# A change to a kernel

A Trainium2 kernel in raw Bass. Each change is traced through the code before it is run; then its result is given, and at the end why.

## The inputs

From the reference program:

~~~python
D_MODEL = 1024
BATCH = 1
SEQ = 256
DEPTH = 2
CHUNK = 64
N_A = DEPTH // 2
N_B = DEPTH - N_A
N_DENSE = (DEPTH + 1) // 2
N_MOE = DEPTH // 2
CONV_WIDTH = 31
HEAD_DIM = 64
N_HEADS = D_MODEL // HEAD_DIM
N_KV_HEADS = 4
GROUP = N_HEADS // N_KV_HEADS
WINDOW_CHUNKS = 2
NUM_BUCKETS = 32
MAX_DISTANCE = 128
D_FF = 2816
N_EXPERTS = 8
TOP_K = 2
D_FF_EXPERT = 3584
EPS = 1e-6
kernel_name = "yoco_conformer_swa_sink_moe"
_drawn_inputs = setup_inputs
def setup_inputs(seed: int = 0) -> dict:
    key = jax.random.key(seed)
    ks = jax.random.split(key, 32)
    f32 = jnp.float32
    def nrm(k, shape, fan_in):
        return jax.random.normal(k, shape, f32) * (fan_in ** -0.5)
    def gain(k, shape):
        return jnp.ones(shape, f32) + 0.01 * jax.random.normal(k, shape, f32)
    def small(k, shape, scale=0.01):
        return scale * jax.random.normal(k, shape, f32)
    D = D_MODEL
    return {
        "x": jax.random.normal(ks[0], (BATCH, SEQ, D), f32),
        "norm_mix_g": gain(ks[1], (DEPTH, D)),
        "norm_ffn_g": gain(ks[2], (DEPTH, D)),
        "conv_pw1_w": nrm(ks[3], (N_A, D, 2 * D), D),
        "conv_pw1_b": small(ks[4], (N_A, 2 * D)),
        "conv_dw_w": nrm(ks[5], (N_A, CONV_WIDTH, D), CONV_WIDTH),
        "conv_dw_b": small(ks[6], (N_A, D)),
        "conv_ln_g": gain(ks[7], (N_A, D)),
        "conv_ln_b": small(ks[8], (N_A, D)),
        "conv_pw2_w": nrm(ks[9], (N_A, D, D), D),
        "conv_pw2_b": small(ks[10], (N_A, D)),
        "kv_norm_g": gain(ks[11], (D,)),
        "w_k": nrm(ks[12], (D, N_KV_HEADS * HEAD_DIM), D),
        "w_v": nrm(ks[13], (D, N_KV_HEADS * HEAD_DIM), D),
        "w_q": nrm(ks[14], (N_B, D, N_HEADS * HEAD_DIM), D),
        "attn_sinks": small(ks[15], (N_B, N_HEADS), 0.5),
        "w_o": nrm(ks[16], (N_B, N_HEADS * HEAD_DIM, D), N_HEADS * HEAD_DIM),
        "rel_bias": small(ks[17], (NUM_BUCKETS, N_HEADS), 0.5),
        "ffd_w_gate": nrm(ks[18], (N_DENSE, D, D_FF), D),
        "ffd_w_up": nrm(ks[19], (N_DENSE, D, D_FF), D),
        "ffd_w_down": nrm(ks[20], (N_DENSE, D_FF, D), D_FF),
        "moe_router_w": nrm(ks[21], (N_MOE, D, N_EXPERTS), D),
        "moe_router_b": small(ks[22], (N_MOE, N_EXPERTS)),
        "moe_w_gate": nrm(ks[23], (N_MOE, N_EXPERTS, D, D_FF_EXPERT), D),
        "moe_w_up": nrm(ks[24], (N_MOE, N_EXPERTS, D, D_FF_EXPERT), D),
        "moe_w_down": nrm(ks[25], (N_MOE, N_EXPERTS, D_FF_EXPERT, D), D_FF_EXPERT),
        "final_norm_g": gain(ks[26], (D,)),
    }
def setup_inputs(seed=0):
    import zlib
    import numpy as np
    out = dict(_drawn_inputs(seed))
    spreads = {}
    factors = {'kv_norm_g': 8.0,
     'attn_sinks': 64.0,
     'final_norm_g': 31.468,
     'conv_ln_b': 2.895,
     'moe_router_b': 8.0}
    for name, (base, spread) in spreads.items():
        noise = np.random.default_rng([zlib.crc32(name.encode()), seed]).standard_normal(out[name].shape)
        drawn = base * np.exp(spread * noise) if base else spread * noise
        out[name] = __import__('jax').numpy.asarray(drawn.astype(out[name].dtype))
    for name, factor in factors.items():
        out[name] = (out[name] * factor).astype(out[name].dtype)
    return out
~~~

## The kernel

This version passes the check below. Parts that the changes do not touch are left out, as marked.

~~~python
import math
from contextlib import ExitStack
import numpy as np
import concourse.bass as bass
from concourse import mybir
P = 128
S = 256
D = 1024
TT = S // P
DC = D // P
HALF = 512
CONV = 31
# ... lines 13 to 42 left out
CV_MIX0, CV_MIX1, CV_FFN0, CV_FFN1, CV_KV, CV_PW1B, CV_DWB, CV_LNG, CV_LNB, CV_ROWS = (0, 8, 16, 24, 32, 40, 56, 64, 72,
# ... lines 44 to 51 left out
def spread(ap, dim, n):
    shape = list(ap.shape)
    shape[dim] = n
    return ap.broadcast_to(shape)
# ... lines 56 to 60 left out
def expert_units():
# ... lines 62 to 65 left out
    return [(kind, b, part) for kind, b in order for part in range(2)]
# ... lines 67 to 76 left out
def trunk(nc, x, norm_mix_g, norm_ffn_g, conv_pw1_w, conv_pw1_b, conv_dw_w, conv_dw_b, conv_ln_g,
# ... lines 78 to 81 left out
    with ctx:
        def sb(name, shape, dt=F32):
            return ctx.enter_context(nc.sbuf_tensor(name, shape, dt))
        def sem(name):
            return ctx.enter_context(nc.semaphore(name))
# ... lines 87 to 89 left out
        both = sb("both", [P, 2 * CHUNK + 2 * DC * S], F32R)
# ... lines 91 to 106 left out
        X = sb("X", [P, TT, D])
        R1 = sb("R1", [P, 2048])
        R2 = sb("R2", [P, DC * (S + CONV - 1)])
        R3 = sb("R3", [P, 3136])
        ident = sb("ident", [P, P])
        ones = sb("ones", [P, P])
        cv = sb("cv", [P, CV_ROWS])
# ... lines 114 to 131 left out
        PB = [ctx.enter_context(nc.psum_tensor(f"bank{b}", [P, HALF], F32)) for b in range(8)]
# ... lines 133 to 135 left out
        hT = R1[:, :].rearrange("p (k s) -> p k s", k=DC)
        hTb = both[:, CHUNK:CHUNK + 2 * DC * S].rearrange("p (k a s) -> p k a s", k=DC, a=2)
        hTh, hTl = hTb[:, :, 0, :], hTb[:, :, 1, :]
        upad = R2[:, :].rearrange("p (k s) -> p k s", k=DC)
        sq = R2[:, 0:2048].rearrange("p (k s) -> p k s", k=DC)
        dw = R3[:, 2816:3072].rearrange("p (k w) -> p k w", k=DC)
        rows = R3[:, 0:1024]
        pw2_bias = R3[:, 0:1024]
        cvrows = R3[0:CV_ROWS, 1024:1152]
        sig = R3[:, 1024:1536].rearrange("p (b s) -> p b s", b=2)
        vA = R3[:, 1536:1536 + DVE_CHUNKS * S].rearrange("p (k s) -> p k s", k=DVE_CHUNKS)
        vB = R1[:, 0:PE_CHUNKS * S].rearrange("p (k s) -> p k s", k=PE_CHUNKS)
        taps = prob[:, :, :, :, :].rearrange("p b t h k -> p (b t h) k")
        ln_std = R1[:, 1024:1280]
        ln_rstd = R1[:, 1280:1536]
        diag = R3[:, 2560:2816].rearrange("p (t c) -> p t c", t=TT)
        onehot = R3[0:BUCKETS, 1152:1152 + DELTAS]
        relb = R3[0:BUCKETS, 1344:1344 + HEADS]
        bias_rows = small[0:HEADS, 0:DELTAS]
        facth = ath[:, :, :].rearrange("p (c t) s -> p c (t s)", c=2)
        factl = atl[:, :, :].rearrange("p (c t) s -> p c (t s)", c=2)
        def fact_parts(i):
# ... lines 158 to 163 stand in the diff
        KTg = KT[:, CHUNK:].rearrange("p (j a s) -> p j a s", j=2, a=2)
        VB = R3[:, 1088:2112].rearrange("p (c d) -> p c d", c=4)
        probT = R1[:, :].rearrange("p (b t h q) -> p b t h q", b=2, t=TT, h=GROUP)
        softm = small[:, 0:192].rearrange("p (g v t h) -> p g v t h", g=KV_HEADS, v=6, t=TT)
        xgh = both[:, 2 * CHUNK + 2 * D:2 * CHUNK + 3 * D].rearrange("p (k s) -> p k s", k=DC)
# ... lines 169 to 172 left out
        act = R3[:, 0:512]
        iota = R3[:, 2816:3072]
        tri = R3[:, 2368:2496]
        iota_i = R3[:, 2112:2368].bitcast(I32)
# ... lines 177 to 207 left out
        stored = sem("stored")
        consts = sem("consts")
        cv_T = sem("cv_T")
        cv_ready = sem("cv_ready")
        squares = sem("squares")
# ... lines 213 to 219 stand in the diff
        glu_ready = sem("glu_ready")
        tap_act = sem("tap_act")
        tap_used = sem("tap_used")
        dwT = sem("dwT")
        v_ready = sem("v_ready")
# ... lines 225 to 232 left out
        x_upd = sem("x_upd")
# ... lines 234 to 236 left out
        fsum_ready = sem("fsum_ready")
# ... lines 238 to 293 left out
        h_high = sem("h_high")
        h_low = sem("h_low")
# ... lines 296 to 335 left out
        def tokens(ap, t):
            return ap[..., t * P:(t + 1) * P]
        def x_bank(t, half):
            return PB[2 * t + half]
        def xT_bank(k):
            return PB[4 + k // 2][:, (k % 2) * S:(k % 2 + 1) * S]
# ... lines 342 to 349 left out
        def _(sp):
# ... lines 351 to 357 left out
            for t in range(TT):
                sp.dma_start(X[:, t, :], x[0, t * P:(t + 1) * P, :]).then_inc(x_in[t], 16)
# ... lines 360 to 371 left out
            gate = ffd_w_gate[0].rearrange("(k p) f -> p k f", p=P)
            up = ffd_w_up[0].rearrange("(k p) f -> p k f", p=P)
            down = ffd_w_down[0].rearrange("(k p) f -> p k f", p=P)
            for n, (kind, i) in enumerate(dense_units()):
                if kind == "g":
                    load(U_FFD + n, gate[:, :, F_BLOCK * i:F_BLOCK * (i + 1)], 8)
                elif kind == "u":
# ... lines 379 to 392 left out
            def load_pass(i, e):
                for u, (kind, b, part) in enumerate(expert_units()):
# ... lines 395 to 414 left out
            sp.dma_start(gF, spread(final_norm_g.rearrange("(a d) -> a d", a=1), 0, P)).then_inc(gf_in, 16)
            for t in range(TT):
                for half in range(2):
                    cols = slice(half * HALF, (half + 1) * HALF)
                    sp.wait_ge(final_ready, 2 * t + half + 1)
                    sp.dma_start(out[0, t * P:(t + 1) * P, cols], X[:, t, cols]).then_inc(stored, 16)
            sp.wait_ge(stored, 16 * 2 * TT)
        @block.gpsimd
        def _(pool):
            pool.memset(ident[:, :], 0.0).then_inc(consts, 1)
            pool.memset(ones[:, :], 1.0 / D).then_inc(consts, 1)
            pool.memset(mhalf[:, :], -0.5).then_inc(consts, 1)
            pool.memset(eps[:, :], EPS).then_inc(consts, 1)
            pool.memset(upad[:, :, 0:CONV - 1], 0.0).then_inc(consts, 1)
            pool.wait_ge(consts, 5)
            pool.affine_select(out=ident[:, :], in_=ident[:, :], compare_op=ALU.not_equal, fill=1.0, base=0,
                               pattern=[[-1, P]], channel_multiplier=1).then_inc(consts, 1)
# ... lines 432 to 438 left out
            pool.dma_start(pw2_bias, spread(conv_pw2_b, 0, P)).then_inc(pw2b_in, 16)
            pool.dma_start(sinks[:, :], spread(attn_sinks, 0, P)).then_inc(late_in, 16)
            pool.dma_start(rb[:, :], spread(moe_router_b, 0, P)).then_inc(late_in, 16)
            pool.dma_start(rw[:, :, :], moe_router_w[0].rearrange("(k p) e -> p k e", p=P)).then_inc(router_in, 16)
            pool.dma_start(gB[:, :], spread(norm_ffn_g[1:2, :], 0, P)).then_inc(router_in, 16)
            pool.wait_ge(bias_row, 1)
            pool.dma_start(scratch, spread(small[0:HEADS, 0:DELTAS].rearrange("h (a d) -> h a d", a=1), 1, CHUNK))\
# ... lines 446 to 449 left out
            pool.memset(ones[:, :], 1.0).then_inc(consts, 1)
            for t in range(TT):
                root(2, t)
            pool.wait_ge(xT_done, 3 * 4)
            pool.iota(iota_i, pattern=[[1, S]], base=0, channel_multiplier=0).then_inc(consts, 1)
            pool.iota(slot_i[:, :], pattern=[[-P, 2]], base=0, channel_multiplier=1).then_inc(slot_count, 1)
            pool.memset(tri, 1.0).then_inc(consts, 1)
            pool.wait_ge(consts, 9)
            pool.affine_select(out=tri, in_=tri, compare_op=ALU.is_gt, fill=0.0, base=0,
                               pattern=[[1, P]], channel_multiplier=-1).then_inc(consts, 1)
# ... lines 460 to 475 left out
            for g in range(KV_HEADS):
                pool.wait_ge(rden_ready, g + 1)
                for t in range(TT):
                    pool.tensor_tensor(prob[:, g % 2, t], prob[:, g % 2, t],
                                       spread(softm[:, g, 5, t, :].rearrange("p (h a) -> p h a", a=1), 2, BAND),
                                       ALU.mult).then_inc(prob_ready, 1)
# ... lines 482 to 485 left out
            for t in range(TT):
                pool.wait_ge(x_upd, B_X + 2 * (t + 1))
                pool.tensor_tensor(hn[:, t, :], X[:, t, :], gB[:, :], ALU.mult).then_inc(hn_ready, 1)
                root(3, t)
            pool.wait_ge(gains_ready, 1)
            for t in range(TT):
                pool.tensor_scalar(first[:, t, :], first[:, t, :], g1[:, t:t + 1], None, ALU.mult)
                ins = pool.tensor_scalar(second[:, t, :], second[:, t, :], g2[:, t:t + 1], None, ALU.mult)
# ... lines 494 to 500 left out
            for t in range(TT):
                pool.tensor_scalar(hn[:, t, :], hn[:, t, :], rstd[:, 3, t:t + 1], None, ALU.mult).then_inc(hn_scaled, 1)
# ... lines 503 to 505 left out
            for t, part in enumerate((0, 1, 0)):
                pool.dma_start(sum_rows[t * P:(t + 1) * P, :], X[:, part, :]).then_inc(sums_begun, 16)
# ... lines 508 to 526 left out
            for t in range(TT):
                pool.dma_start(X[:, t, :], sum_rows[t * P:(t + 1) * P, :]).then_inc(x_back[t], 16)
# ... lines 529 to 531 left out
        def _(sa):
            vectors = [(CV_MIX0, norm_mix_g.rearrange("l (k p) -> (l k) p", p=P)),
                       (CV_FFN0, norm_ffn_g.rearrange("l (k p) -> (l k) p", p=P)),
# ... lines 535 to 541 left out
            def norm_square(n, t, junk):
                if n == 0:
                    sa.wait_ge(x_in[t], 16)
                else:
                    sa.wait_ge(x_upd, 4 * (n - 1) + 2 * (t + 1))
                sa.activation(junk[:, t * D:(t + 1) * D], X[:, t, :], ACT.Square,
                              accum_out=ss[:, n, t:t + 1]).then_inc(squares, 1)
            def norm_squares(n, junk):
                for t in range(TT):
                    norm_square(n, t, junk)
            def norm_out(n, dst, gain):
                for k in (0, 1, 4, 5):
                    sa.wait_ge(xT_done, 4 * n + k // 2 + 1)
                    sa.mul(dst[:, k, :], xT_bank(k), cv[:, gain + k:gain + k + 1]).then_inc(hT_act, 1)
            norm_squares(0, R1)
# ... lines 557 to 559 left out
            def make_taps(some):
                for m, (c, w) in some:
                    if m >= DIAGS:
                        sa.wait_ge(tap_used, m - DIAGS + 1)
                    sa.mul(taps[:, m % DIAGS, :], ident[:, :], dw[:, c, w:w + 1]).then_inc(tap_act, 1)
            for c in range(DC):
# ... lines 566 to 568 left out
                elif c == 4:
# ... lines 570 to 573 left out
                sa.activation(sig[:, c % 2, :], PB[2 + c // 2 % 2][:, (c % 2) * S:(c % 2 + 1) * S], ACT.Sigmoid,
                              bias=cv[:, CV_PW1B + DC + c:CV_PW1B + DC + c + 1]).then_inc(sig_ready, 1)
            def taps_to(c):
                return SHARED_TAPS + CONV * (c - DVE_CHUNKS)
            def conv_out(c):
                sa.wait_ge(tap_used, taps_to(c))
                sa.activation(v_chunk(c), PB[4 + c - DVE_CHUNKS][:, 0:S], ACT.Identity,
                              bias=cv[:, CV_DWB + c:CV_DWB + c + 1]).then_inc(v_act, 1)
# ... lines 582 to 589 left out
            for t in range(TT):
                for part, (lo, hi) in enumerate(((0, DVE_CHUNKS), (DVE_CHUNKS, DC))):
                    sa.wait_ge(vc_ready, 2 * t + part + 1)
                    sa.activation(tokens(sq[:, lo:hi, :], t), tokens(vA if part == 0 else vB, t),
# ... lines 594 to 599 left out
            for t in range(TT):
                for c in range(DC):
                    sa.wait_ge(vn_ready, 2 * t + (1 if c < DVE_CHUNKS else 2))
                    sa.activation(tokens(sq[:, c, :], t), tokens(v_chunk(c), t), ACT.Silu,
                                  bias=cv[:, CV_LNB + c:CV_LNB + c + 1],
                                  scale=cv[:, CV_LNG + c:CV_LNG + c + 1]).then_inc(s_ready, 1)
            def high_parts(n, later=0):
                for h in range(2):
                    if n >= U_MOE or half_no(n, h) >= SPLITS:
                        sa.wait_ge(halves_used, later * PASS_HALVES + (half_no(n, h) - SPLITS + 1))
                    if h == 0:
                        landed(sa, n, later)
                    sa.copy(wh[:, place(n, h), :], ring_half(n, h)).then_inc(wh_ready, 1)
            def norm_high(n, dst, gain):
# ... lines 614 to 619 stand in the diff
                sa.wait_ge(fact_ready, i + 1)
# ... lines 621 to 628 stand in the diff
                    sa.wait_ge(fact_ready, i - 1)
# ... lines 630 to 636 stand in the diff
                    sa.copy(frest[:, i % 2, 1, c, :], PB[6 + c][:, S:]).then_inc(frest_ready, 1)
                if 0 < i < FB - 1:
                    high_parts(dense_at["g", i + 1])
                fact_high(i)
                if i + 1 < FB:
                    high_parts(dense_at["u", i + 1])
            high_parts(dense_at["d", FB - 1])
            high_parts(U_KV)
            norm_squares(2, R1)
            norm_high(2, hTh, CV_KV)
# ... lines 647 to 653 stand in the diff
            for a in range(2):
                sa.copy(KTg[64 * a:64 * a + 64, :, 1, :],
                        PB[0][64:128, :].rearrange("p (j s) -> p j s", j=2)).then_inc(k_evicted, 1)
            sa.wait_ge(v_evicted, 3)
            sa.copy(VB[:, 1:4:2, :], PB[1][:, :].rearrange("p (c d) -> p c d", c=2)).then_inc(v_evicted, 1)
            high_parts(U_Q + 1)
            def queries(g):
                product_done(sa, U_Q + g)
                sa.mul(QT[:, 2 * g:2 * g + 2, :], q_bank(g)[:, :], HD ** -0.5).then_inc(q_ready, 1)
# ... lines 663 to 670 left out
            def probs_T(g):
                for t in range(TT):
                    sa.wait_ge(pT_done, TT * g + t + 1)
                    sa.copy(probT[:, g % 2, t], PB[own_bank(g) + t][:, :]).then_inc(pT_act, 1)
# ... lines 675 to 693 left out
            def router_in_T(t):
                sa.wait_ge(hrT_done, t + 1)
                sa.copy(tokens(hrT[:, 0:4, :], t), PB[4 + 2 * t][:, :].rearrange("p (k s) -> p k s", k=4))\
                    .then_inc(hrT_act, 1)
            def token_high(t):
                sa.wait_ge(hn_ready, t + 1)
                sa.wait_ge(rstd_ready, 3 * TT + t + 1)
                sa.mul(hnh[:, t, :], hn[:, t, :], rstd[:, 3, t:t + 1]).then_inc(hnh_ready, 1)
            norm_square(3, 0, R1)
            router_in_T(0)
            norm_square(3, 1, R1)
# ... lines 705 to 710 left out
            def take_rows():
                for half in range(2):
                    sa.wait_ge(rows_done, half + 1)
                    sa.copy(xg_rows[:, half * HALF:(half + 1) * HALF], PB[5 + half][:, :]).then_inc(rows_ready, 1)
            def take_xg(i):
                for q in range(2):
                    sa.wait_ge(gathered, 2 * i + q + 1)
                    sa.copy(xgh[:, 4 * q:4 * q + 4, :], PB[5 + q][:, :].rearrange("p (k s) -> p k s", k=4))\
                        .then_inc(xgh_ready, 1)
            def split_high(i, kind, b):
                for part in range(2):
                    high_parts(expert_at[kind, b, part], i)
# ... lines 723 to 725 left out
            def act_high(i, b):
                sa.wait_ge(actT_done, i * EB + (b + 1))
                sa.copy(ath[:, :, :], PB[2][:, :].rearrange("p (j s) -> p j s", j=4)).then_inc(ath_ready, 1)
            def expert_pass(i, last):
# ... lines 730 to 736 left out
                sa.copy(gate_now[:, :], slot_sums[:, 2:3]).then_inc(gate_moved, 1)
                if last:
                    sa.wait_ge(place_done, 1)
                    sa.copy(placeT[:, :], PB[7][:, 0:S]).then_inc(place_ready, 1)
# ... lines 741 to 754 left out
                for half in range(2):
                    cols = slice(half * HALF, (half + 1) * HALF)
                    if last:
                        sa.mul(yh[:, cols], PB[3 + half][:, :], gate_now[:, 0:1]).then_inc(y_high, 1)
                    else:
                        sa.mul(y_rows[:, cols], PB[3 + half][:, :], gate_now[:, 0:1]).then_inc(y_ready, 1)
# ... lines 761 to 772 left out
            for t in range(TT):
                sa.wait_ge(x_final, t + 1)
                sa.activation(R1[:, t * D:(t + 1) * D], X[:, t, :], ACT.Square,
                              accum_out=ss[:, 4, t:t + 1]).then_inc(squares, 1)
        @block.tensor
        def _(pe):
            used = [0]
            def consume(ins):
                used[0] += 1
                ins.then_inc(units_used, 1)
            def keep_busy(bank, n):
                for _ in range(n):
                    pe.matmul(PB[bank][:, 0:P], ident[:, :], ident[:, :], start=True, stop=True)
            pe.wait_ge(consts, 6)
# ... lines 787 to 792 stand in the diff
                    for k in range(DC):
                        mm = pe.matmul(xT_bank(k)[:, t * P:(t + 1) * P], X[:, t, k * P:(k + 1) * P], diag[:, t, :],
                                       start=True, stop=True)
                        if t == TT - 1 and k % 2:
                            mm.then_inc(xT_done, 1)
            def h_ready(n, k):
                pe.wait_ge(hT_dve if k // 2 % 2 else hT_act, 4 * n + k // 4 * 2 + k % 2 + 1)
            norm_T(0)
            pe.wait_ge(taps_in, 32)
            for c in range(DC):
                mm = pe.transpose(PB[3][:, 32 * c:32 * c + CONV], rows[32:32 + CONV, c * P:(c + 1) * P],
                                  ident[32:32 + CONV, 32:32 + CONV])
# ... lines 805 to 824 left out
            def add_to_mean(chunks):
                for c in chunks:
# ... lines 827 to 830 left out
                    mm = pe.matmul(PB[7][:, 0:S], ones[:, :], v_chunk(c), start=(c == 0), stop=(c == DC - 1))
# ... lines 832 to 844 left out
            keep_busy(1, 10)
            for t in range(TT):
                for c in range(DC):
                    pe.wait_ge(sq_ready, 2 * t + (1 if c < DVE_CHUNKS else 2))
                    mm = pe.matmul(PB[3 - t][:, 0:P], ones[:, :], tokens(sq[:, c, :], t), start=(c == 0),
                                   stop=(c == DC - 1))
                mm.then_inc(var_done, 1)
# ... lines 852 to 857 stand in the diff
                    w = slot(U_PW2 + k // 2).rearrange("p (k f) -> p k f", k=2)
                    for half in range(2):
                        mm = pe.matmul(x_bank(t, half)[:, :], tokens(sq[:, k, :], t),
                                       w[:, k % 2, half * HALF:(half + 1) * HALF], start=(k == 0),
                                       stop=(k == DC - 1))
                    if t == TT - 1 and k % 2:
# ... lines 864 to 870 stand in the diff
                return mm
            def parts(n, h, cols):
                return wh[:, place(n, h), cols], wl[:, place(n, h), cols]
            def column_product(n, banks, act_parts, ready):
                for h in range(2):
# ... lines 876 to 884 left out
            def row_product(n, banks, act_parts, first, last):
# ... lines 886 to 888 left out
                for h, t in order:
# ... lines 890 to 898 left out
                    elif last and h == 1:
                        mm.then_inc(tile_done, 1)
            def wide_product(n, banks, ready):
                for h in range(2):
                    split_done(pe, n, h)
                    for q in range(4):
                        k = 4 * h + q
                        ready(k)
                        for c in range(2):
                            wide, narrow = parts(n, h, slice(q * S + c * P, q * S + (c + 1) * P))
                            pe.matmul(banks[c][:, :], wide, hTb[:, k, :, :].rearrange("p a s -> p (a s)"),
# ... lines 910 to 925 stand in the diff
                if i == 0:
                    pe.wait_ge(x_upd, A_X)
                row_product(dense_at["d", i], x_bank, fact_parts(i), i == 0, i == FB - 1)
            dense_in(0)
            for i in range(1, FB):
                dense_in(i)
                dense_out(i - 1)
            dense_out(FB - 1)
# ... lines 934 to 940 stand in the diff
                    if t == 0 and k % 4 == 0:
                        split_done(pe, U_KV + 1, k // 4)
                    mm = three_passes(PB[1][:, t * S:(t + 1) * S], (tokens(hTh[:, k, :], t), tokens(hTl[:, k, :], t)),
                                      parts(U_KV + 1, k // 4, slice(k % 4 * S, (k % 4 + 1) * S)),
                                      k == 0, k == DC - 1)
            mm.then_inc(halves_used, 2)
            def query_product(g):
                if g >= 2:
                    pe.wait_ge(q_ready, g - 1)
                elif g == 1:
# ... lines 951 to 972 left out
            def values(g):
                for t in range(TT):
                    pe.wait_ge(prob_ready, TT * g + t + 1)
                    for r in range(GROUP):
                        mm = pe.transpose(PB[own_bank(g) + t][:, r * P:(r + 1) * P], prob[:, g % 2, t, r, :], ident[:, :])
# ... lines 978 to 989 left out
            def out_product(j):
# ... lines 991 to 994 left out
                row_product(U_O + j, x_bank, (hTh[:, 2 * j:2 * j + 2, :], hTl[:, 2 * j:2 * j + 2, :]), j == 0,
# ... lines 996 to 1012 left out
            for t in range(TT):
                pe.wait_ge(x_upd, B_X + 2 * (t + 1))
                for k in range(DC):
                    mm = pe.transpose(PB[4 + 2 * t + k // 4][:, k % 4 * P:(k % 4 + 1) * P], X[:, t, k * P:(k + 1) * P],
                                      ident[:, :])
                mm.then_inc(hrT_done, 1)
                if t == 0:
                    keep_busy(0, 3)
# ... lines 1021 to 1028 left out
            keep_busy(3, 11)
            pe.wait_ge(mask_ready, 1)
            pe.wait_ge(consts, 10)
            pe.matmul(PB[2][:, 0:E], tri, mask[:, 0, :], start=True, stop=True)
            pe.matmul(PB[2][:, E:2 * E], tri, mask[:, 1, :], start=True, stop=False)
            pe.matmul(PB[2][:, E:2 * E], ones[:, :], mask[:, 0, :], start=False, stop=True).then_inc(rank_done, 1)
            pe.matmul(PB[3][:, 0:E], ones[:, :], mask[:, 0, :], start=True, stop=False)
            pe.matmul(PB[3][:, 0:E], ones[:, :], mask[:, 1, :], start=False, stop=True).then_inc(counts_done, 1)
            keep_busy(7, 4)
# ... lines 1038 to 1053 left out
            def gather_T(i, begun):
                for q in range(2):
                    begun(q)
                    for k in range(4):
                        ch = (4 * q + k) * P
                        mm = pe.transpose(PB[5 + q][:, k * P:(k + 1) * P], xg_rows[:, ch:ch + P], ident[:, :])
                    mm.then_inc(gathered, 1)
            def expert_in(i, kind, b):
                bank = PB[0 if kind == "g" else 1]
                if b:
                    pe.wait_ge(sil_ready if kind == "g" else act_ready, i * EB + b)
                for part in range(2):
                    n = expert_at[kind, b, part]
                    if kind == "g" and b == 0:
# ... lines 1068 to 1100 left out
            def transpose_act(i, b):
                pe.wait_ge(act_ready, i * EB + (b + 1))
                for j in range(4):
                    mm = pe.transpose(PB[2][:, j * P:(j + 1) * P], act[:, j * P:(j + 1) * P], ident[:, :])
# ... lines 1105 to 1114 left out
            def expert_pass(i, last):
                if last:
                    for t in range(TT):
                        mm = pe.transpose(PB[7][:, t * P:(t + 1) * P], pick[:, t, :].bitcast(F32), ident[:, :])
# ... lines 1119 to 1155 left out
        def _(ve):
            chain = [0]
            def link(ins):
                chain[0] += 1
                ins.then_inc(dve, 1)
                ve.wait_ge(dve, chain[0])
            def mean_square(n, t):
                ve.wait_ge(squares, TT * n + t + 1)
                ve.tensor_scalar(ms[:, n, t:t + 1], ss[:, n, t:t + 1], 1.0 / D, EPS, ALU.mult, ALU.add)\
                    .then_inc(ms_ready, 1)
            def root_done(n, t):
                ve.wait_ge(rstd_ready, TT * n + t + 1)
            def scale_diag(n, t):
                root_done(n, t)
                ve.tensor_scalar(diag[:, t, :], ident[:, :], rstd[:, n, t:t + 1], None, ALU.mult)\
                    .then_inc(diag_ready, 1)
            def norm_out(n, dst, gain):
                for k in (2, 3, 6, 7):
                    ve.wait_ge(xT_done, 4 * n + k // 2 + 1)
                    ve.tensor_scalar(dst[:, k, :], xT_bank(k), cv[:, gain + k:gain + k + 1], None, ALU.mult)\
                        .then_inc(hT_dve, 1)
            def add_mix(n, t):
                if t == 0:
                    ve.wait_ge(tile_done, n)
                else:
                    product_done(ve, (U_FFD, U_KV, U_MOE)[n - 1] - 1)
                for half in range(2):
                    xs = X[:, t, half * HALF:(half + 1) * HALF]
                    ve.tensor_tensor(xs, x_bank(t, half)[:, :], xs, ALU.add).then_inc(x_upd, 1)
            mean_square(0, 0)
            mean_square(0, 1)
            ve.wait_ge(cv_T, 1)
            ve.tensor_copy(cv[:, :], PB[0][:, 0:CV_ROWS]).then_inc(cv_ready, 1)
            ve.wait_ge(consts, 6)
            scale_diag(0, 0)
            scale_diag(0, 1)
# ... lines 1192 to 1199 left out
            ve.wait_ge(xT_done, 4)
            for t in range(TT):
                ve.tensor_tensor(X[:, t, :], X[:, t, :], pw2_bias, ALU.add).then_inc(x_biased, 1)
            ve.wait_ge(cv_ready, 2)
            def glu(c):
                ve.wait_ge(sig_ready, c + 1)
                ve.scalar_tensor_tensor(out=upad[:, c, CONV - 1:], in0=PB[c // 2 % 2][:, (c % 2) * S:(c % 2 + 1) * S],
                                        scalar=cv[:, CV_PW1B + c:CV_PW1B + c + 1], in1=sig[:, c % 2, :],
                                        op0=ALU.add, op1=ALU.mult).then_inc(glu_ready, 1)
            def conv_tap(c, w):
                v = v_chunk(c)
                if w == 0:
                    ins = ve.tensor_scalar(v, upad[:, c, 0:S], dw[:, c, 0:1], cv[:, CV_DWB + c:CV_DWB + c + 1],
                                           ALU.mult, ALU.add)
                else:
                    ins = ve.scalar_tensor_tensor(out=v, in0=upad[:, c, w:w + S], scalar=dw[:, c, w:w + 1], in1=v,
                                                  op0=ALU.mult, op1=ALU.add)
# ... lines 1217 to 1222 left out
            for m, (c, w) in enumerate(vector_taps()):
# ... lines 1224 to 1227 left out
                elif c == DVE_CHUNKS and w == SHARED_TAPS:
# ... lines 1229 to 1239 left out
            for t in range(TT):
                mean = tokens(PB[7], t).rearrange("p (a s) -> p a s", a=1)
                ve.tensor_tensor(tokens(vA, t), tokens(vA, t), spread(mean, 1, DVE_CHUNKS), ALU.subtract)\
                    .then_inc(vc_ready, 1)
                ve.tensor_tensor(tokens(vB, t), tokens(vB, t), spread(mean, 1, PE_CHUNKS), ALU.subtract)\
                    .then_inc(vc_ready, 1)
            for t in range(TT):
                ve.wait_ge(std_ready, t + 1)
                link(ve.reciprocal(tokens(ln_rstd, t), tokens(ln_std, t)))
                r = tokens(ln_rstd, t).rearrange("p (a s) -> p a s", a=1)
                ve.wait_ge(vc_ready, 2 * t + 2)
                ve.tensor_tensor(tokens(vA, t), tokens(vA, t), spread(r, 1, DVE_CHUNKS), ALU.mult)\
                    .then_inc(vn_ready, 1)
                ve.tensor_tensor(tokens(vB, t), tokens(vB, t), spread(r, 1, PE_CHUNKS), ALU.mult)\
                    .then_inc(vn_ready, 1)
            def low_parts(n, later=0):
                for h in range(2):
                    ve.wait_ge(wh_ready, later * PASS_HALVES + (half_no(n, h) + 1))
                    ve.tensor_tensor(wl[:, place(n, h), :], ring_half(n, h), wh[:, place(n, h), :].bitcast(F32),
                                     ALU.subtract).then_inc(wl_ready, 1)
            norm_parts = [0]
            def norm_low(high_part, low_part, gain):
                for k in range(DC):
                    if k % 2 == 0:
                        norm_parts[0] += 2
                        ve.wait_ge(h_high, norm_parts[0])
                    ve.scalar_tensor_tensor(out=low_part[:, k, :], in0=xT_bank(k), scalar=cv[:, gain + k:gain + k + 1],
                                            in1=high_part[:, k, :].bitcast(F32), op0=ALU.mult,
                                            op1=ALU.subtract).then_inc(h_low, 1)
            ve.wait_ge(router_in, 32)
            ve.tensor_tensor(rw[:, :, :], rw[:, :, :],
                             spread(cv[:, CV_FFN1:CV_FFN1 + DC].rearrange("p (k a) -> p k a", a=1), 2, E),
                             ALU.mult).then_inc(rwg_ready, 1)
            ve.wait_ge(late_in, 32)
            ve.tensor_scalar(nsinks[:, :], sinks[:, :], -1.0, None, ALU.mult).then_inc(nsinks_ready, 1)
# ... lines 1275 to 1285 stand in the diff
                    ve.wait_ge(frest_ready, 4 * i + c + 1)
# ... lines 1287 to 1297 stand in the diff
                                 ALU.mult).then_inc(fact_ready, 1)
                if 0 < i < FB - 1:
                    low_parts(dense_at["g", i + 1])
                ve.wait_ge(facth_ready, i + 1)
                ve.tensor_tensor(fact_parts(i)[1], fact[:, i % 2], fact_parts(i)[0].bitcast(F32), ALU.subtract)\
                    .then_inc(factl_ready, 1)
# ... lines 1304 to 1307 left out
            for t in range(TT):
                add_mix(2, t)
                mean_square(2, t)
                scale_diag(2, t)
            norm_low(hTh, hTl, CV_KV)
            low_parts(U_KV + 1)
            for k in range(DC):
                if k % 2 == 0:
                    ve.wait_ge(q_high, k + 2)
                ve.scalar_tensor_tensor(out=ql[:, k, :], in0=xT_bank(k), scalar=cv[:, CV_MIX1 + k:CV_MIX1 + k + 1],
                                        in1=qh[:, k, :].bitcast(F32), op0=ALU.mult, op1=ALU.subtract)\
# ... lines 1319 to 1332 left out
            ve.wait_ge(consts, 8)
            ve.wait_ge(slot_count, 1)
            link(ve.tensor_copy(slot_no[:, :], slot_i[:, :]))
            link(ve.tensor_scalar(spare_row[:, :], slot_no[:, 0:1], float(S), None, ALU.add))
            link(ve.memset(token_cols[:, :, 1:2], 1.0))
            for t in range(TT):
                link(ve.tensor_scalar(token_cols[:, t, 0:1], slot_no[:, 0:1], float(t * P - S), None, ALU.add))
            link(ve.tensor_scalar(slot_no[:, 1:2], slot_no[:, 0:1], -1.0, None, ALU.mult))
            link(ve.tensor_copy(iota, iota_i))
            link(ve.memset(tabf, 0.0))
            link(ve.tensor_copy(tabf[:, 0:E], iota[:, 0:E]))
            link(ve.memset(tabf[:, 16 + E:16 + MAX_PASSES], float(P)))
            def softmax_front(g):
# ... lines 1346 to 1355 left out
                link(ve.tensor_reduce(softm[:, g, 0], prob[:, g % 2], AX.X, ALU.max))
                nsk = spread(nsinks[:, GROUP * g:GROUP * g + GROUP].rearrange("p (a h) -> p a h", a=1), 1, TT)
                sk = spread(sinks[:, GROUP * g:GROUP * g + GROUP].rearrange("p (a h) -> p a h", a=1), 1, TT)
                ve.scalar_tensor_tensor(out=softm[:, g, 1], in0=softm[:, g, 0], scalar=-1.0, in1=nsk, op0=ALU.mult,
# ... lines 1360 to 1362 left out
            def softmax_sum(g):
                ve.wait_ge(exp_done, g + 1)
                link(ve.tensor_tensor(softm[:, g, 3], softm[:, g, 3], softm[:, g, 4], ALU.add))
                ve.reciprocal(softm[:, g, 5], softm[:, g, 3]).then_inc(rden_ready, 1)
            def heads_out(g):
                ve.wait_ge(pv_done, g + 1)
                o = PB[own_bank(g)][:, :].rearrange("p (t j q) -> p t j q", t=TT, j=2)
                hi = hTh[:, 2 * g:2 * g + 2, :].rearrange("p j (t q) -> p t j q", t=TT)
                lo = hTl[:, 2 * g:2 * g + 2, :].rearrange("p j (t q) -> p t j q", t=TT)
                ve.tensor_copy(hi, o).then_inc(oh_ready, 1)
                ve.wait_ge(oh_ready, g + 1)
                ve.tensor_tensor(lo, o, hi.bitcast(F32), ALU.subtract).then_inc(o_ready, 1)
# ... lines 1375 to 1392 left out
            add_mix(3, 0)
            mean_square(3, 0)
            add_mix(3, 1)
            def router_in_T(t):
                ve.wait_ge(hrT_done, t + 1)
                ve.tensor_copy(tokens(hrT[:, 4:8, :], t), PB[5 + 2 * t][:, :].rearrange("p (k s) -> p k s", k=4))\
                    .then_inc(hrT_dve, 1)
            def token_low(t):
                ve.wait_ge(hnh_ready, t + 1)
                ve.scalar_tensor_tensor(out=hnl[:, t, :], in0=hn[:, t, :], scalar=rstd[:, 3, t:t + 1],
                                        in1=hnh[:, t, :].bitcast(F32), op0=ALU.mult,
                                        op1=ALU.subtract).then_inc(hnl_ready, 1)
            def choose(t):
                root_done(3, t)
                ve.wait_ge(logits_done, t + 1)
                link(ve.scalar_tensor_tensor(out=logit[:, t, :], in0=PB[t][:, 0:E], scalar=rstd[:, 3, t:t + 1],
                                             in1=rb[:, :], op0=ALU.mult, op1=ALU.add))
                link(ve.max(best[:, t, :], logit[:, t, :]))
                link(ve.max_index(best_i[:, t, :], best[:, t, :], logit[:, t, :]))
                link(ve.tensor_copy(bestf[:, t, :], best_i[:, t, :]))
                link(ve.tensor_scalar(first[:, t, :], iota[:, 0:E], bestf[:, t, 0:1], None, ALU.is_equal))
                link(ve.tensor_scalar(second[:, t, :], iota[:, 0:E], bestf[:, t, 1:2], None, ALU.is_equal))
            router_in_T(0)
            mean_square(3, 1)
# ... lines 1417 to 1421 left out
            ve.tensor_tensor(gap.rearrange("p (t a) -> p t a", a=1), best[:, :, 1:2], best[:, :, 0:1], ALU.subtract)\
# ... lines 1423 to 1426 left out
            link(ve.scalar_tensor_tensor(out=rankm, in0=PB[2][:, 0:2 * E].rearrange("p (t e) -> p t e", t=TT),
                                         scalar=1.0, in1=mask, op0=ALU.add, op1=ALU.mult))
            link(ve.tensor_scalar(rankm, rankm, -1.0, None, ALU.add))
# ... lines 1430 to 1433 left out
            link(ve.tensor_scalar(g2, gexp, 1.0, None, ALU.add))
            link(ve.reciprocal(g1, g2))
            ve.tensor_tensor(g2, gexp, g1, ALU.mult).then_inc(gains_ready, 1)
# ... lines 1437 to 1445 left out
            def take_rows(i):
# ... lines 1447 to 1449 left out
                ve.scalar_tensor_tensor(out=slot_sums[:, 3:4], in0=slot_sums[:, 1:2], scalar=slot_no[:, 1:2],
                                        in1=slot_sums[:, 0:1], op0=ALU.mult, op1=ALU.add).then_inc(row_step, 1)
                ve.wait_ge(row_step, 2 * i + 2)
                ve.tensor_tensor(row_next[:, :], slot_sums[:, 3:4], spare_row[:, :], ALU.add).then_inc(idx_ready, 1)
            def take_xg(i):
                for q in range(2):
                    ve.wait_ge(xgh_ready, 2 * i + q + 1)
                    ve.tensor_tensor(xgl[:, 4 * q:4 * q + 4, :], PB[5 + q][:, :].rearrange("p (k s) -> p k s", k=4),
                                     xgh[:, 4 * q:4 * q + 4, :].bitcast(F32), ALU.subtract).then_inc(xgl_ready, 1)
            def split_low(i, kind, b):
                for part in range(2):
                    low_parts(expert_at[kind, b, part], i)
            link(ve.tensor_scalar(over, PB[3][:, 0:E], float(P), None, ALU.is_gt))
            link(ve.tensor_tensor_scan(cum, ones[:, 0:E], over, 0.0, ALU.mult, ALU.add))
            link(ve.tensor_tensor(wide, over, iota[:, 0:E], ALU.mult))
            for j in range(MAX_PASSES - E):
                link(ve.scalar_tensor_tensor(out=best[:, 0, :], in0=cum, scalar=float(j + 1), in1=wide,
                                             op0=ALU.is_equal, op1=ALU.mult, accum_out=tabf[:, E + j:E + j + 1]))
            link(ve.tensor_scalar(tabf[:, 32:33], cum[:, E - 1:E], float(E), None, ALU.add))
            link(ve.tensor_scalar(tabf[:, 33:34], cum[:, E - 1:E], float(E - 1), None, ALU.add))
# ... lines 1470 to 1477 left out
            def act_low(i, b):
                ve.wait_ge(ath_ready, i * EB + (b + 1))
                ve.tensor_tensor(atl[:, :, :], PB[2][:, :].rearrange("p (j s) -> p j s", j=4),
                                 ath[:, :, :].bitcast(F32), ALU.subtract).then_inc(atl_ready, 1)
            def gate_up(i, b):
                ve.wait_ge(sil_ready, i * EB + (b + 1))
                product_done(ve, expert_at["u", b, 1], i)
                ve.tensor_tensor(act, PB[1][:, :], act, ALU.mult).then_inc(act_ready, 1)
# ... lines 1486 to 1491 left out
            def expert_pass(i, last):
# ... lines 1493 to 1518 left out
                else:
                    for half in range(2):
                        cols = slice(half * HALF, (half + 1) * HALF)
                        ve.wait_ge(y_high, half + 1)
                        ve.scalar_tensor_tensor(out=yl[:, cols], in0=PB[3 + half][:, :], scalar=gate_now[:, 0:1],
                                                in1=yh[:, cols].bitcast(F32), op0=ALU.mult,
                                                op1=ALU.subtract).then_inc(y_low, 1)
# ... lines 1526 to 1536 left out
            def final_scale(t, half):
                cols = slice(half * HALF, (half + 1) * HALF)
                root_done(4, t)
                ve.scalar_tensor_tensor(out=X[:, t, cols], in0=X[:, t, cols], scalar=rstd[:, 4, t:t + 1],
                                        in1=gF[:, cols], op0=ALU.mult, op1=ALU.mult).then_inc(final_ready, 1)
# ... lines 1542 to 1552 left out
    half, exact = BUCKETS // 2, BUCKETS // 4
# ... lines 1554 to 1575 left out
~~~

## The check

Each version is built for the chip and then run in the instruction-level simulator with its race detector on. The run must end, and the outputs must be finite and agree with the reference within bounds. A version can fail by a data race, a semaphore race, a deadlock, NaN or inf, wrong values, a read of memory that it has not written, or a refusal by the build. The simulator fills memory that was never written with NaN and refuses most reads of bytes that still belong to an earlier tile.

## Change 1, to the kernel above

~~~diff
--- before.py
+++ after.py
@@ -158,6 +158,7 @@
             return (qh[:, 0:2, :], ql[:, 0:2, :]) if i == FB - 1 else (facth, factl)
         fsil = R3[:, 0:1024].rearrange("p (b c) -> p b c", b=2)
         fact = R3[:, 1024:2048].rearrange("p (b j s) -> p b j s", b=2, j=2)
+        row1 = R3[:, 2048:2304].rearrange("p (a s) -> p a s", a=1)
         frest = R2[:, 0:2048].rearrange("p (b a c s) -> p b a c s", b=2, a=2, c=2)
         QT = R2[:, 0:2048].rearrange("p (k s) -> p k s", k=DC)
         KT = R3[:, 0:CHUNK + KV_HEADS * S]
@@ -213,7 +214,11 @@
         ms_ready = sem("ms_ready")
         rstd_ready = sem("rstd_ready")
         diag_ready = sem("diag_ready")
+        row_made = sem("row_made")
+        row_scale = sem("row_scale")
         xT_done = sem("xT_done")
+        xT_first = sem("xT_first")
+        frow_ready = sem("frow_ready")
         hT_act = sem("hT_act")
         hT_dve = sem("hT_dve")
         sig_ready = sem("sig_ready")
@@ -614,6 +619,12 @@
                 for k in range(DC):
                     sa.wait_ge(xT_done, 4 * n + k // 2 + 1)
                     sa.mul(dst[:, k, :], xT_bank(k), cv[:, gain + k:gain + k + 1]).then_inc(h_high, 1)
+            def norm_high_tile(t, done, base=0):
+                for k in range(DC):
+                    if k % 2 == 0:
+                        sa.wait_ge(done, base + k // 2 + 1)
+                    sa.mul(tokens(hTh[:, k, :], t), tokens(xT_bank(k), t), cv[:, CV_FFN0 + k:CV_FFN0 + k + 1])\
+                        .then_inc(h_high, 1)
             def fact_high(i):
                 if 0 < i < FB - 1:
                     product_done(sa, dense_at["d", i - 1])
@@ -621,8 +632,12 @@
                 sa.copy(fact_parts(i)[0], fact[:, i % 2]).then_inc(facth_ready, 1)
             high_parts(dense_at["g", 0])
             high_parts(dense_at["u", 0])
-            norm_squares(1, R1)
-            norm_high(1, hTh, CV_FFN0)
+            norm_square(1, 0, R1)
+            norm_high_tile(0, xT_first)
+            norm_high_tile(1, xT_done, 4)
+            norm_square(1, 1, R1)
+            sa.wait_ge(row_made, 1)
+            sa.copy(row1[:, 0, :], PB[0][:, 0:S]).then_inc(row_scale, 1)
             for i in range(FB):
                 product_done(sa, dense_at["g", i])
                 if i >= 2:
@@ -630,7 +645,7 @@
                 for c in range(2):
                     sa.copy(frest[:, i % 2, 0, c, :], PB[4 + c][:, S:]).then_inc(frest_ready, 1)
                 high_parts(dense_at["d", i - 1] if i else dense_at["g", 1])
-                sa.wait_ge(fsum_ready, i + 1)
+                sa.wait_ge(frow_ready, i + 1)
                 sa.activation(fsil[:, i % 2, :], fsil[:, i % 2, :], ACT.Silu).then_inc(fsil_ready, 1)
                 product_done(sa, dense_at["u", i])
                 for c in range(2):
@@ -647,7 +662,7 @@
             high_parts(U_KV + 1)
             for k in range(DC):
                 if k % 2 == 0:
-                    sa.wait_ge(h_low, DC + k + 2)
+                    sa.wait_ge(h_low, 2 * DC + k + 2)
                 sa.mul(qh[:, k, :], xT_bank(k), cv[:, CV_MIX1 + k:CV_MIX1 + k + 1]).then_inc(q_high, 1)
             high_parts(U_Q)
             product_done(sa, U_KV)
@@ -787,6 +802,19 @@
             keep_busy(1, 17)
             pe.wait_ge(params_in, 16 * 7)
             pe.transpose(PB[0][:, 0:CV_ROWS], cvrows, ident[0:CV_ROWS, 0:CV_ROWS]).then_inc(cv_T, 1)
+            def raw_T(n, t, done):
+                for half in range(2):
+                    pe.wait_ge(x_upd, 4 * (n - 1) + 2 * t + half + 1)
+                    for k in range(4 * half, 4 * half + 4):
+                        mm = pe.transpose(xT_bank(k)[:, t * P:(t + 1) * P], X[:, t, k * P:(k + 1) * P], ident[:, :])
+                        if done is not None and k % 2:
+                            mm.then_inc(done, 1)
+            def scale_row(n):
+                pe.wait_ge(diag_ready, TT * n + TT)
+                pe.wait_ge(consts, 7)
+                for t in range(TT):
+                    mm = pe.matmul(PB[0 if n == 1 else 2][:, t * P:(t + 1) * P], ones[:, :], diag[:, t, :], start=True, stop=True)
+                mm.then_inc(row_made, 1)
             def norm_T(n):
                 for t in range(TT):
                     pe.wait_ge(diag_ready, TT * n + t + 1)
@@ -852,6 +880,8 @@
             keep_busy(1, 10)
             for t in range(TT):
                 for k in range(DC):
+                    if t == 1 and k == 4:
+                        raw_T(1, 0, xT_first)
                     if t == 0 and k % 2 == 0:
                         landed(pe, U_PW2 + k // 2)
                     pe.wait_ge(s_ready, DC * t + k + 1)
@@ -864,7 +894,8 @@
                         consume(mm)
                 if t == 0:
                     mm.then_inc(tile_done, 1)
-            keep_busy(7, 10)
+            keep_busy(0, 2)
+            raw_T(1, 1, xT_done)
             def three_passes(out_bank, a, b, start, stop, **kw):
                 for n, (lhs, rhs) in enumerate(((a[0], b[0]), (a[1], b[0]), (a[0], b[1]))):
                     mm = pe.matmul(out_bank, lhs, rhs, start=start and n == 0, stop=stop and n == 2, **kw)
@@ -910,16 +941,15 @@
                                       start=(k == 0), stop=False)
                             mm = pe.matmul(banks[c][:, 0:S], narrow, hTh[:, k, :], start=False, stop=(k == DC - 1))
                     mm.then_inc(halves_used, 1)
-            norm_T(1)
             def dense_in(i):
                 for kind, bank, free in (("g", 4, fsum_ready), ("u", 6, fact_ready)):
                     if i:
                         pe.wait_ge(free, i)
-                    elif kind == "g":
-                        pe.wait_ge(h_low, 4)
+                    elif kind == "u":
+                        scale_row(1)
                     def ready(k):
                         if i == 0 and kind == "g":
-                            pe.wait_ge(h_low, k + 1)
+                            pe.wait_ge(h_low, DC + k + 1)
                     wide_product(dense_at[kind, i], (PB[bank], PB[bank + 1]), ready)
             def dense_out(i):
                 pe.wait_ge(factl_ready, i + 1)
@@ -934,7 +964,7 @@
             norm_T(2)
             pe.wait_ge(x_upd, B_X)
             def kv_input(k):
-                pe.wait_ge(h_low, DC + k + 1)
+                pe.wait_ge(h_low, 2 * DC + k + 1)
             column_product(U_KV, lambda j: PB[0][:, j * S:(j + 1) * S], (hTh, hTl), kv_input)
             for t in range(TT):
                 for k in range(DC):
@@ -1275,11 +1305,22 @@
             low_parts(dense_at["g", 0])
             low_parts(dense_at["u", 0])
             ve.wait_ge(x_biased, 2)
-            for t in range(TT):
-                add_mix(1, t)
-                mean_square(1, t)
-                scale_diag(1, t)
-            norm_low(hTh, hTl, CV_FFN0)
+            def norm_low_tile(t):
+                for k in range(DC):
+                    norm_parts[0] += 1
+                    ve.wait_ge(h_high, norm_parts[0])
+                    ve.scalar_tensor_tensor(out=tokens(hTl[:, k, :], t), in0=tokens(xT_bank(k), t),
+                                            scalar=cv[:, CV_FFN0 + k:CV_FFN0 + k + 1],
+                                            in1=tokens(hTh[:, k, :], t).bitcast(F32), op0=ALU.mult,
+                                            op1=ALU.subtract).then_inc(h_low, 1)
+            add_mix(1, 0)
+            mean_square(1, 0)
+            scale_diag(1, 0)
+            norm_low_tile(0)
+            add_mix(1, 1)
+            norm_low_tile(1)
+            mean_square(1, 1)
+            scale_diag(1, 1)
             for i in range(FB):
                 product_done(ve, dense_at["g", i])
                 for c in range(2):
@@ -1287,11 +1328,17 @@
                     ins = ve.tensor_tensor(fsil[:, i % 2, c * S:(c + 1) * S], PB[4 + c][:, 0:S], frest[:, i % 2, 0, c, :],
                                            ALU.add)
                 ins.then_inc(fsum_ready, 1)
+                if i == 0:
+                    ve.wait_ge(row_scale, 1)
+                ve.wait_ge(fsum_ready, i + 1)
+                gate = fsil[:, i % 2, :].rearrange("p (c s) -> p c s", c=2)
+                ve.tensor_tensor(gate, gate, spread(row1, 1, 2), ALU.mult).then_inc(frow_ready, 1)
                 low_parts(dense_at["d", i - 1] if i else dense_at["g", 1])
                 product_done(ve, dense_at["u", i])
                 for c in range(2):
                     ve.wait_ge(frest_ready, 4 * i + 2 + c + 1)
                     link(ve.tensor_tensor(fact[:, i % 2, c, :], PB[6 + c][:, 0:S], frest[:, i % 2, 1, c, :], ALU.add))
+                link(ve.tensor_tensor(fact[:, i % 2], fact[:, i % 2], spread(row1, 1, 2), ALU.mult))
                 ve.wait_ge(fsil_ready, i + 1)
                 ve.tensor_tensor(fact[:, i % 2].rearrange("p j s -> p (j s)"),
                                  fact[:, i % 2].rearrange("p j s -> p (j s)"), fsil[:, i % 2, :],
~~~

### Trace

1. Hunks in order.
 - row1: alias R3[:, 2048:2304].
 - Semaphores row_made, row_scale, xT_first, frow_ready.
 - ACT norm_high_tile: reads xT banks 4 to 7 per token tile, writes hTh, increments h_high.
 - ACT sequence: squares and tiles are interleaved, then row1 is copied from PB[0].
 - ACT silu now waits on frow_ready.
 - ACT q loop waits h_low 2*DC+k+2.
 - PE raw_T and scale_row: X, ident, ones, diag, banks 4 to 7, bank 0.
 - PE pw2 loop: raw_T(1, 0) at t=1, k=4; afterwards keep_busy(0, 2) and raw_T(1, 1) replace keep_busy(7, 10).
 - PE dense_in: norm_T(1) goes, the wait `pe.wait_ge(h_low, 4)` goes, scale_row(1) arrives before "u", and ready waits DC+k+1.
 - PE kv_input: threshold 2*DC+k+1.
 - DVE: norm_low_tile, reordered adds, and multiplications by row1 in gate and up.

2. Arithmetic of the idea. raw_T transposes the unscaled X, hTh/hTl hold gain*x, and the token scale is applied after the linear gate and up products, before the silu and in the up factor. scale_row computes ones.T @ diag, which is rstd per token on every partition provided ones holds 1.0. ones starts as 1/D. Counting consts: five memsets, one affine_select (6), `pool.memset(ones[:, :], 1.0)` (7), iota (8), tri (9), affine_select (10), which agrees with the waits for 8, 9 and 10. `pe.wait_ge(consts, 7)` therefore means ones is 1.0. Values are right.

3. Could the PE wait inside the pw2 loop deadlock? At t=1, k=4 raw_T(1, 0) needs x_upd 1, then 2. These come from add_mix(1, 0), which waits tile_done 1, given at the end of t=0. Before it DVE runs low_parts for g0 and u0, which need the ring loads. The loads may need slots freed by pw2; two pw2 units (k=1 and k=3) are already consumed at that point. With four or more ring slots u0 has a place. The slot count is left out, so this rests on an unseen number, but nothing printed makes a cycle.

4. keep_busy(0, 2) writes PB[0], which is x_bank(0, 0). Could DVE still be reading it? PE has passed x_upd 1 and 2 in raw_T(1, 0), and add_mix(1, 0) increments those after its reads. Ordered. The transposes go to banks 4 to 7 while the open pw2 groups are in banks 2 and 3, so no first_mm clears a live group's bits.

5. raw_T(1, 1) writes the second half of each chunk in banks where ACT and DVE read the first half of each chunk for tile 0. Can they collide, given that the Trainium skill's PSUM page counts a conflict by bank and quadrant? raw_T(1, 1) waits x_upd 3 first. DVE issues add_mix(1, 1) after norm_low_tile(0), and its queue is strict FIFO with the pipe drained between operations; each norm_low_tile(0) step waited on h_high 1 to 8, so ACT's tile 0 reads ended too. Within one raw_T, a count is given per odd k, which is one whole bank (k//2), so readers start only on finished banks. This closes.

6. Counts.
 - xT_first reaches 4; norm_high_tile(0) waits 1 to 4.
 - xT_done goes from 4 to 8; norm_high_tile(1, xT_done, 4) waits 5 to 8.
 - h_high reaches 16; norm_parts also reaches 16, so norm_low for n=2 starts at 18.
 - h_low reaches 16 and then 24, so kv_input's 17 to 24 and the q loop's 18 to 24 fit.

7. The removed wait. dense_in(0) with "g" passes (PB[4], PB[5]) to wide_product. The same banks hold xT_bank(0..3): `PB[4 + k // 2]` puts k=0,1 in bank 4 and k=2,3 in bank 5. Previously `pe.wait_ge(h_low, 4)` held PE until DVE had read all four chunks. Is there still something that does so?
 First trip, i=0, h=0, q=0: split_done covers only the weight halves (low_parts of g0 precedes add_mix on DVE); ready(0) waits h_low >= DC+0+1 = 9. That is tile 0's eight plus tile 1's k=0.
 Then for c=0 and c=1 the matmul writes `banks[c][:, :]`, all 512 columns of bank 4 and of bank 5, with start=(k == 0).
 At h_low 9, DVE still has tile 1's k=1 (bank 4, columns 384 to 511), k=2 and k=3 (bank 5) to read. ACT's matching `sa.mul(tokens(hTh[:, k, :], t), tokens(xT_bank(k), t), ...)` for them is tied only to xT_done, not to PE's later write.

8. Can another wait close it? PE's last waits before are x_upd 3 and 4 in raw_T(1, 1), which precede norm_low_tile(1) on DVE. scale_row's diag_ready wait comes only before "u", after the whole "g" product. ready(1) waits 10, but after the k=0 matmuls have been issued. Nothing orders h_low 10, 11 and 12 or their reads before the first g matmul. Consequence: PE writes banks 4 and 5 while DVE reads k=1 (and ACT and DVE read k=2, 3), in the same bank and quadrants; the values read would also be products instead of x.

9. Remaining places.
 - Banks 6 and 7 for "u": g's ready(7) needs h_low 16, so those reads are done.
 - Bank 0 for scale_row: x_upd 4 is already seen; dense_out(0) reuses it only after factl_ready, behind row_scale.
 - row1 at 2048:2304 overlaps iota_i (2112:2368), which is written after xT_done 12, after the dense part.
 - gate waits fsum_ready, and silu waits frow_ready. The up multiply sits between a link and the final multiply.
 - Operands: one PSUM input at most per DVE instruction; row1 is in SBUF.

10. Weighing. The one certain fault on the printed lines is the first g matmul in banks 4 and 5 with only h_low 9 awaited, four chunks short of 12 counted from tile 0's eight. It is met before any output could be compared. The ring-slot question is weak. The forecast is a data race on PSUM banks 4 and 5.

Verdict before the run: it fails with a data race (chance of passing: 4 in 100).

### Result

The version failed with a data race.

~~~text
PsumBankConflict: PSUM bank conflict (core 0): DVE READ(bank4) and the earlier Activation READ(bank4) both use PSUM bank 4, partitions 0-31, and nothing orders them: the earlier instruction is Activation instruction #129 and engine DVE is only synchronized with Activation instructions through #128.
Prior Instruction I-1243 : ACT Activation out=[dt.float32r@both_set+576:[[4224, 128], [1, 128]]] in=[dt.float32@bank4_set+256:[[512, 128], [1, 128]], 0, dt.float32@cv_set+17:[[80, 128], [1, 1]], 0] func=ActivationFunctionType.Identity  update:S[h_high]++1
Current Instruction I-7098 : DVE TensorScalarPtr wait:S[h_high]>=1 out=[dt.float32r@both_set+320:[[4224, 128], [1, 128]]] in=[dt.float32@bank4_set:[[512, 128], [1, 128]], dt.float32@cv_set+16:[[80, 128], [1, 1]], dt.float32@both_set+64:[[4224, 128], [1, 128]]] op0=AluOpType.mult reverse0=False op1=AluOpType.subtract reverse1=False apply_transpose=False is_tensor_scalar_addr=False is_scalar_tensor_tensor=True is_tensor_tensor_scan=False negate_second_output=False  update:S[h_low]++1
~~~

## Trying a fix

The message sets a DVE read of bank 4 against the earlier Activation instruction #129, also a read of bank 4. DVE waits `h_high` >= 1 and reads offset 0, chunk 0 of tile 0; ACT's read at +256 is chunk 1, since `xT_bank(k)` puts two chunks in a bank. `norm_low_tile` adds 1 to `norm_parts` per chunk, so the count covers #128 only. `norm_low` added 2 on each even k. One repair is to have both ACT reads of a bank awaited before DVE enters it; pairing the DVE waits does this for all four banks and both tiles, leaving the final count at 16. The same bank sharing underlies step 7: the first "g" product writes banks 4 and 5 after `h_low` 9, but needs 8 + 4 = 12.

~~~diff
--- before.py
+++ after.py
@@ -946,5 +946,7 @@
                     if i:
                         pe.wait_ge(free, i)
-                    elif kind == "u":
+                    elif kind == "g":
+                        pe.wait_ge(h_low, DC + 4)
+                    else:
                         scale_row(1)
                     def ready(k):
@@ -1308,6 +1310,7 @@
             def norm_low_tile(t):
                 for k in range(DC):
-                    norm_parts[0] += 1
-                    ve.wait_ge(h_high, norm_parts[0])
+                    if k % 2 == 0:
+                        norm_parts[0] += 2
+                        ve.wait_ge(h_high, norm_parts[0])
                     ve.scalar_tensor_tensor(out=tokens(hTl[:, k, :], t), in0=tokens(xT_bank(k), t),
                                             scalar=cv[:, CV_FFN0 + k:CV_FFN0 + k + 1],
~~~

DVE now waits for 2, 4, 6, 8 and then 10 to 16, so ACT has left each bank; `x_upd` 3 still separates tile 0's DVE reads from tile 1. `h_low` 12 frees banks 4 and 5 before the "g" product, and 16 frees banks 6 and 7 before "u". Neither wait makes a cycle on printed lines. The main risk is a second fault in left-out lines, such as an alias of `row1` or the earlier writes to `hTh`. A pass is likely. Chance of passing: 80 in 100.

The patched version passed the check.

The run confirms that the kernel with both hunks passes the whole check, which is not a run on a chip. The patch cures the fault. It gives up DVE's start on an even chunk before ACT has read the odd one, and the start of the "g" product at `h_low` 9, and keeps the unscaled transposes and the late `row1` scale. The `pe.wait_ge(h_low, DC + 4)` hunk was not tested alone.

## Why change 1 failed

The deciding rule is in the Trainium skill's PSUM page and in the message: two engines may not use one bank and quadrant at once, reads against reads included. Before the change, `if k % 2 == 0` with `norm_parts[0] += 2` in `norm_low` kept ACT and DVE apart.

The page measured ScalarE-read with VectorE-read raising `PSUM_COLLISION`, with colliding readers mostly getting wrong data and fewer elements wrong for smaller reads. So where the two reads overlap on a chip, the run would be expected to end with that error and the reads may return wrong values (not run).

The second fault falls under the same rule, with a TensorE write against reads. It also breaks the order of reuse: a matmul may overwrite `xT_bank` data only after its last reader. The removed `pe.wait_ge(h_low, 4)` had kept that order for banks 4 and 5.

The trace in hindsight. The outcome was reached by a wrong cause: steps 7 and 8 blamed the first g matmul, while the message names an ACT read against a DVE read in tile 0, earlier.

Step 5 had the bank and the h_high waits in hand but tested only PE against the readers, never ACT against DVE.

Step 10, "The one certain fault", is false: there are two. Its "four chunks short of 12" is false too: 12 − 9 = 3.

The second fault is real on the printed code (not run by itself); the patched version removes it with `pe.wait_ge(h_low, DC + 4)`.

Step 3 rested on left-out slot counts; the message shows tile 0's readers running, and the patched version ran to its end, so that wait is no deadlock.

To carry over. When a change makes the hand-over between ScalarE and VectorE finer, check which PSUM bank each chunk lies in: if both engines read chunks of one bank in the same quadrants, a wait must cover each read of the other engine there that could overlap, whichever chunk it reads, because two reads also collide.
